# A change to a kernel

A Trainium2 kernel in raw Bass. Each change is traced through the code before it is run; then its result is given, and at the end why.

## The inputs

From the reference program:

~~~python
D_MODEL = 1024
BATCH = 1
SEQ = 2048
DEPTH = 1
DEC_BATCH = 8
DEC_SEQ = 8
PAST_LEN = 4096
PAGE_SIZE = 128
N_MIXERS = 4
W_GRP = D_MODEL // N_MIXERS
D_IN = 9 * W_GRP
LRU_HEADS = 4
LRU_HD = W_GRP // LRU_HEADS
LRU_CONV = 4
LRU_C = 8.0
SCONV_W = 3
S5_CH = 16
S5_GROUPS = W_GRP // S5_CH
S5_STATE = 64
ATT_HEADS = 4
HEAD_DIM = W_GRP // ATT_HEADS
PATTERNS = ((128, 1), (512, 4), (2048, 16))
MAX_WINDOW = 2048
Q_BLK = 128
REL_BUCKETS = 32
REL_MAX_DIST = 2048
N_GROUPS = 4
EXP_PER_GROUP = 8
N_EXPERTS = N_GROUPS * EXP_PER_GROUP
TOP_K = 2
D_EXPERT = 512
MOE_BLK = 128
EPS = 1e-6
NEG = -1e30
kernel_name = 'hybrid_parallel_groups_decode_step'
~~~

The reference program's inputs, by name, type and shape:

~~~text
x_prompt: float32 [1, 2048, 1024]
x_sample: float32 [8, 8, 1024]
c_prompt: float32 [1, 1024]
c_sample: float32 [8, 1024]
state_lru_h: float32 [1, 8, 256]
state_lru_conv: float32 [1, 8, 3, 256]
state_sconv: float32 [1, 8, 2, 256]
state_s5_re: float32 [1, 8, 16, 64]
state_s5_im: float32 [1, 8, 16, 64]
cache_win_k: float32 [1, 8, 2048, 4, 64]
cache_win_v: float32 [1, 8, 2048, 4, 64]
rel_bias: float32 [32, 4]
mod_w: float32 [1, 1024, 6144]
mod_b: float32 [1, 6144]
norm_mix: float32 [1, 1024]
norm_ffn: float32 [1, 1024]
w_in: float32 [1, 1024, 2304]
lru_conv_w: float32 [1, 4, 256]
lru_conv_b: float32 [1, 256]
lru_wa: float32 [1, 4, 64, 64]
lru_ba: float32 [1, 256]
lru_wx: float32 [1, 4, 64, 64]
lru_bx: float32 [1, 256]
lru_lambda: float32 [1, 256]
sconv_w: float32 [1, 3, 256]
s5_log_dt: float32 [1, 16]
s5_a_re: float32 [1, 16, 64]
s5_a_im: float32 [1, 16, 64]
s5_b_re: float32 [1, 16, 64, 16]
s5_b_im: float32 [1, 16, 64, 16]
s5_c_re: float32 [1, 16, 16, 64]
s5_c_im: float32 [1, 16, 16, 64]
s5_d: float32 [1, 256]
s5_glu_w: float32 [1, 256, 512]
s5_glu_b: float32 [1, 512]
q_norm: float32 [1, 64]
k_norm: float32 [1, 64]
out_norm: float32 [1, 1024]
w_out: float32 [1, 1024, 1024]
router_g_w: float32 [1, 1024, 4]
router_g_b: float32 [1, 4]
router_e_w: float32 [1, 1024, 32]
router_e_b: float32 [1, 32]
moe_w_gate: float32 [1, 32, 1024, 512]
moe_w_up: float32 [1, 32, 1024, 512]
moe_w_down: float32 [1, 32, 512, 1024]
~~~

## The kernel

This version passes the check below. Parts that the changes do not touch are left out, as marked.

~~~python
from contextlib import ExitStack
import numpy as np
import concourse.bass as bass
from concourse import mybir
F32 = mybir.dt.float32
I32 = mybir.dt.int32
ALU = mybir.AluOpType
ACT = mybir.ActivationFunctionType
AX = mybir.AxisListType
P = 128
D = 1024
KT = D // P
# ... lines 13 to 72 left out
def build(nc, A, O):
    with ExitStack() as ctx:
# ... lines 75 to 153 left out
        so = take(64)
# ... lines 155 to 211 left out
        w0 = [take(4096, m_at + 3072 + 4096 * n) for n in range(3)]
        w1 = [take(4096, kc_at + 4096 * n) for n in range(3)]
        wg, wu, wd = ([w[n].rearrange("p (k n) -> p k n", k=k) for w in (w0, w1)] for n, k in ((0, KT), (1, KT), (2, 4)))
        assert kc_at + 3 * 4096 <= vc_at + 4096
        yb = take(2 * 1024, vc_at + 6144).rearrange("p (s d) -> p s d", s=2)
        g2p = take(1024, vc_at + 8192)
        fac = take(1024, vc_at + 9216)
        assert vc_at + 8192 + 2048 <= m_at
        top[0] = s5_at
        xg = take(2 * 1024).rearrange("p (s d) -> p s d", s=2)
        xgT = take(2 * 1024).rearrange("p (s k t) -> p s k t", s=2, k=KT)
        gs = take(512)
        hh = take(512)
        hhT = take(512).rearrange("p (k t) -> p k t", k=4)
        tabi = take(P).bitcast(I32)
        blk, two, used, par, wland = (tabi[q:q + 1] for q in range(5))
        wfree = take(NE + 2).bitcast(I32)
        nadd, ngat = wfree[0:1, NE:NE + 1], wfree[0:1, NE + 1:NE + 2]
        tokc = take(2).bitcast(I32)
        cur_at = top[0]
        cur = take(4).bitcast(I32).rearrange("p (s w) -> p s w", s=2)
        curf = take(4, cur_at).rearrange("p (s w) -> p s w", s=2)
        sidx = take(2).bitcast(I32)
        assert top[0] <= h_at
        modw = take(4 * 4096, m_at + 2912).rearrange("p (n k m) -> p n k m", n=4, k=KT)
        rst1 = take(T, m_at)
        cT = take(72, m_at + T).rearrange("p (k b) -> p k b", b=9)
        cS = take(72, hfin_at).rearrange("p (k b) -> p k b", b=9)
        sqb = take(KT * 512, ff_at).rearrange("p (k t) -> p k t", k=KT)
        mrow = take(2 * 512, w_at + 3072 + T).rearrange("p (n m) -> p n m", n=2)
        ssum = take(2 * 512, w_at + 3072 + T + 1024).rearrange("p (n t) -> p n t", n=2)
        modrow = take(2 * 512, v_at).rearrange("p (n m) -> p n m", n=2)
        eps_c = sm[:, 399:400]
        def stage_a(j):
            return sm[:, 40 + 36 * j:76 + 36 * j]
        def stage_b(j):
            return sm[:, 112 + 18 * j:130 + 18 * j]
        def dram(name, shape, dt=F32):
            return nc.dram_tensor(name, shape, dt).ap()
        mod_d = dram("mod_d", (9, 6144))
        z_d = dram("z_d", (12, P, T))
        y5_d = dram("y5_d", (2, P, T))
        mix_d = dram("mix_d", (6, P, T))
        qkT_d = dram("qkT_d", (4, P, T))
        tab_d = dram("tab_d", (4, L1 + L2 + L3))
        sk1_d = dram("sk1_d", (4, P, L1))
        sk2_d = dram("sk2_d", (4, P, L2))
        sk3_d = dram("sk3_d", (4, NS, L3))
        att_d = dram("att_d", (2, TP, 264))
        smp_d = dram("smp_d", (NB, 4, NS, 64))
        h2_d = dram("h2_d", (T, D))
        tok_d = dram("tok_d", (P * NBLK, 4), I32)
        tok_v = tok_d.rearrange("(p b) w -> p b w", p=P)
        def zc(i, *cs):
            return [("z", i, c) for c in (cs or range(5))]
        def tile(i):
            return ([("qkv", i)] if i < NT else []) + ([("qkn", i - 1)] if 1 <= i <= NT else []) + ([("qkt", i - 2)] if i >= 2 else [])
        SCHEDULE = [("mod",), ("norm1",), *zc(0), ("s5par",), *zc(1, 0, 1), ("modp", 0), *zc(1, 2, 3, 4), *zc(2), ("modp", 1), ("s5tab", 0), *zc(3),
                    ("s5prep", 0), *zc(4, 0, 1), ("s5a", 0, 0), *zc(4, 2), ("s5a", 0, 1), *zc(4, 3), ("s5a", 0, 2),
                    *zc(4, 4), *zc(5, 0), ("s5a", 0, 3), *zc(5, 1, 2), ("s5b", 0), *zc(5, 3, 4), *zc(6, 0), ("s5c", 0), ("s5tab", 1),
                    *zc(6, 1, 2, 3, 4), *zc(7, 0), ("s5prep", 1), *zc(7, 1, 2, 3), ("s5a", 1, 0), *zc(7, 4), *zc(8, 0), ("s5a", 1, 1),
                    *zc(8, 1), ("s5a", 1, 2), *zc(8, 2), ("s5a", 1, 3), *zc(8, 3, 4), ("s5b", 1), *zc(9, 0, 1, 2), ("s5c", 1),
                    *zc(9, 3, 4), *zc(10, 0, 1, 2), ("gluy",), *zc(10, 3, 4), ("tabl",), ("glu", 0), *zc(11, 0, 1), ("wq",), *zc(11, 2, 3, 4), ("glu", 1),
                    ("gluo",), ("sqC",), *tile(0), *tile(1), ("tab",), ("outC",), ("Ac", 0), *tile(2), ("outCn",), ("A", 0), ("Aw", 0), ("Ac", 1),
                    *tile(3), ("tabs", 0), ("Ap", 0), ("As", 0), *tile(4), *tile(5), ("A", 1), ("Aw", 1), *tile(6), ("tabs", 1), ("Ap", 1), ("As", 1), *tile(7),
                    ("sqA",), ("B", 0), *tile(8), ("outA",), ("outAn",), *tile(9), ("tabs", 2), ("B", 1), *tile(10), ("sqB",), *tile(11), ("outB",),
                    ("outBn",), *tile(12), *tile(13), ("ldq", 0), *tile(14), ("ldq", 1), *tile(15), ("ldq", 2), *tile(16), *tile(17), *tile(18),
                    ("ldq", 3), ("ldq", 4), ("bar", 1), ("smp",)]
        BLOCKS = []
        for c in range(4):
            for n in range(4 * c, 4 * c + 4):
                k0 = max(n - 1, 0)
                BLOCKS.append((0, c, slice(n * QB, (n + 1) * QB), slice(k0 * QB, (n + 1) * QB), range(k0, n + 1)))
            for r in range(4):
                BLOCKS.append((1, c, slice(r + 4 * QB * c, r + 4 * (QB * (c + 1) - 1) + 1, 4),
                               slice(r, r + 4 * (QB * (c + 1) - 1) + 1, 4), range(4 * r, 4 * r + c + 1)))
        NU = 4 * len(BLOCKS)
        def unit(u):
            pair = [("au", u), ("au", u + 1)] if u % 2 == 0 else []
            return [(f, n) for f, n in [("ao", u - 3), *pair, ("at", u - 1), ("ap", u - 2)] if 0 <= n < NU]
# ... lines 292 to 309 stand in the diff
                   [("n2", i - 1), ("m2", i + 1), ("l", i - 2), ("mx", i + 1), ("xt", i)],
                   [("m3", i + 1)],
                   [("n3", i - 1)],
                   [("pe", i, 0), ("ma", i + 2), ("st", i - 1)],
                   [("mo", i + 1)],
# ... lines 315 to 339 stand in the diff
        B7 = {s: n for n, s in enumerate(s for s in SCHEDULE if s[0] in ("mo", "t", "l", "rk"))}
        SCHEDULE += [("moe",)]
        def batch(b):
            return range(4 * b, min(4 * b + 4, NT))
        TILES = {"A": 10, "s5prep": 4, "s5a": 4, "s5b": 5, "s5c": 8, "outA": 5, "outB": 5, "outC": 5, "glu": 10, "qkt": 1, "tab": 7}
        base = ring_plan(SCHEDULE, TILES)
        RB = 4
        def mx(n):
            return bank[3 + n % RB][:, :]
        def mx_take(pe, n):
            if n >= RB:
                pe.wait_ge(S(f"mx_free{n % RB}"), n // RB)
        DONE = ("s5prep", "s5b", "gluo", "outCn", "As", "outAn", "B", "outBn")
        MIX = [s for s in SCHEDULE if s[0] in DONE]
        def done_before(*step):
            return sum(1 for s in MIX if SCHEDULE.index(s) < SCHEDULE.index(step))
        SUMB = (3, 4, 3, 4, 5)
        AFK = 5
        OUTN = {"outC": 1, "outA": 2, "outB": 3, "sqC": 1, "sqA": 2, "sqB": 3}
        OUTS = {"C": (7, 8), "A": (7, 8), "B": (4, 0)}
        SQRS = {"C": (0, 1), "A": (0, 1), "B": (1, 3)}
        def run(steps):
            for step in SCHEDULE:
                f = steps.get(step[0])
                if f:
                    f(step, *step[1:])
        def barrier(eng):
            def f(step, n):
                eng.sem_inc(S("phase"), 1)
                eng.wait_ge(S("phase"), 5 * n)
                if n == 1:
                    if eng is nc.sync:
                        for name in FIRST[:len(SECOND)]:
                            eng.sem_clear(S(name))
                        eng.drain().then_inc(S("cleared"), 1)
                    eng.wait_ge(S("cleared"), 1)
                    eng.sem_inc(S("second_part"), 1)
            return f
        def rows(i):
            return min(P, T - i * P)
        def entry(eng, row, n, lo=0, hi=1):
            return eng.value_load(row[0:1, bass.ds(n, 1)], min_val=lo, max_val=hi)
        def skipped(eng, signals):
            for name, before, n in signals:
                eng.wait_ge(S(name), before)
                eng.sem_inc(S(name), n)
        def groups(eng, body, signals=None):
            body(0)
            with eng.Fori(1, LAST) as it:
                with eng.If(entry(eng, used, it * 2) > 0):
                    body(it)
                if signals is not None:
                    with eng.Else():
                        skipped(eng, signals(it))
            with eng.If(entry(eng, used, LAST * 2) > 0):
                body(LAST)
            if signals is not None:
                with eng.Else():
                    skipped(eng, signals(LAST))
        block = ctx.enter_context(nc.Block())
        @block.sync
        def _(sp):
            def mod(step):
                sp.dma_start(cT, A["cT"]).then_inc(S("ld_vec"), 16)
                sp.dma_start(vec, A["vec"]).then_inc(S("ld_vec"), 16)
                sp.dma_start(ident, A["ident"]).then_inc(S("ld_ident"), 16)
                sp.dma_start(jmat, A["jmat"]).then_inc(S("ld_ident"), 16)
                def part(c):
                    t0, w = CHUNKS[c]
                    sp.dma_start(hT[:, :, t0:t0 + w], A["xT"][:, :, t0:t0 + w]).then_inc(S(f"ld_x{c}"), 16)
                def weights(n):
                    sp.dma_start(modw[:, n], A["mod_w"][n]).then_inc(S(f"ld_modw{n}"), 16)
                def first(i):
                    sp.dma_start(wz[:, i], A["w_z"][i]).then_inc(S(f"ld_wz{i}"), 16)
                weights(0)
                weights(1)
                part(0)
                weights(2)
                weights(3)
                part(1)
                first(0)
# ... lines 421 to 423 left out
                first(1)
                first(2)
# ... lines 426 to 521 left out
            def smp_out(step, hf):
                sp.wait_ge(S("smp_o"), hf + 1)
                sp.dma_start(smp_d[4 * hf:4 * hf + 4].rearrange("b h s c -> (b h s) c"), so).then_inc(S("st_smp"), 16)
# ... lines 525 to 592 left out
            run({"mod": mod, "modp": modp, "z": z, "wq": wq, "qkv": qkv, "qkt": qkt, "tabl": tabl, "tabs": tab, "ldq": ldq, "bar": bar,
                 "ao": att_out, "so": smp_out, "ma": row_att, "mx": row_in, "xt": row_x, "st": row_out, "grow": grows,
# ... lines 595 to 816 left out
        def _(act):
# ... lines 818 to 999 left out
            def smp_exp(step, hf):
                act.wait_ge(S("smp_max"), hf + 1)
                link(act.activation(spp, sss, ACT.Exp, bias=sst[:, 1:2], accum_out=sst[:, 2:3]))
                act.sem_inc(S("smp_exp"), 1)
            def smp_turned(step, hf, q):
                act.wait_ge(S("smp_pT"), 3 * hf + q + 1)
# ... lines 1006 to 1115 left out
            run({"mod": mod, "s5par": s5par, "norm1": norm1, "z": z, "A": lru, "Aw": decay, "s5c": s5_out, "gluy": gluy,
                 "glu": glu, "sqA": out_sq, "sqB": out_sq, "sqC": out_sq, "outA": out, "outB": out, "outC": out, "qkv": qkv, "qkn": qkn,
                 "qkt": qkt, "bar": bar, "tab": tab, "au": att_exp, "at": att_turned, "sE": smp_exp, "sT": smp_turned,
# ... lines 1119 to 1121 left out
        def _(dve):
# ... lines 1123 to 1513 left out
            def smp_max(step, hf):
                dve.wait_ge(S("ld_ts"), 16 * 17)
                tb = ts[:, 0:2048].rearrange("p (m r) -> p r m", r=16)
                dve.wait_ge(S("smp_s"), 4 * hf + 4)
                if hf:
# ... lines 1519 to 1528 left out
            def smp_out(step, hf):
                dve.wait_ge(S("smp_pv"), 4 * hf + 4)
# ... lines 1531 to 1533 left out
                if hf:
                    dve.wait_ge(S("st_smp"), 16)
                link(dve.tensor_reduce(so, sov.rearrange("p (h c) -> p c h", h=4), AX.X, ALU.add))
                link(TS(so, so, sst[:, 3:4], None, ALU.mult))
# ... lines 1538 to 1777 left out
            run({"modp": modp, "s5par": s5par, "norm1": norm1, "Ac": conv, "Ap": lru, "As": scan, "B": sconv, "s5tab": s5tab,
                 "s5prep": s5prep, "s5a": s5_in, "s5b": s5_turn, "gluy": gluy, "gluo": gluo, "outAn": out, "outBn": out, "outCn": out,
                 "qkv": qkv, "qkn": qkn, "bar": barrier(dve),
                 "au": att_max, "at": att_turned, "ao": att_out, "smp": smp, "sB": smp_max, "so": smp_out, "growv": grows,
# ... lines 1782 to 1784 left out
        def _(pe):
# ... lines 1786 to 1981 left out
            def smp_scores(step, pair, c):
                hf, p = divmod(pair, 2)
# ... lines 1984 to 1988 left out
                if hf and p == 0:
# ... lines 1990 to 2004 left out
            def smp_turn(step, hf, q):
                pe.wait_ge(S("smp_exp"), hf + 1)
# ... lines 2007 to 2011 left out
            def smp_pv(step, pair, part):
                hf = pair // 2
                two = [(b, slice(32 * (b % 4), 32 * (b % 4) + 32)) for b in (2 * pair, 2 * pair + 1)]
                if part == 0:
                    pe.wait_ge(S("smp_pt"), 3 * hf + 3)
# ... lines 2017 to 2165 left out
            run({"modp": modp, "norm1": norm1, "z": z, "A": lru, "s5prep": s5prep, "s5a": s5_in, "s5b": s5_turn, "s5c": s5_out,
                 "glu": glu, "outA": out, "outB": out, "outC": out, "qkv": qkv, "qkt": qkt, "bar": barrier(pe),
                 "tab": tab, "au": att_scores, "at": att_turn, "ap": att_pv, "sS": smp_scores, "sT": smp_turn, "sV": smp_pv,
# ... lines 2169 to 2174 left out
def _table_constants():
# ... lines 2176 to 2182 left out
    for d, n in ((d1, near(d1) * 1), (d2, mid(d2) * 1 + far(d2)), (d3, near(d3) * 1 + mid(d3) + far(d3))):
        oh = (np.arange(BK)[:, None] == _bucket(np.clip(d, 0, None))[None]) * (n > 0)
        add = np.where(n > 0, np.log(np.maximum(n, 1)), NEG)
        out.append(np.concatenate([oh, add[None]], axis=0))
# ... lines 2187 to 2272 left out
~~~

## The check

Each version is built for the chip and then run in the instruction-level simulator with its race detector on. The run must end, and the outputs must be finite and agree with the reference within bounds. A version can fail by a data race, a semaphore race, a deadlock, NaN or inf, wrong values, a read of memory that it has not written, or a refusal by the build. The simulator fills memory that was never written with NaN and refuses most reads of bytes that still belong to an earlier tile. The race detector takes semaphore waits and drains, with what follows from them, as order. Queue order serves between TensorE's matmuls and transposes, except in the row-tile case below; on another engine it does not order a compute instruction's write after an earlier compute instruction's read, whatever the distance. It also counts as data races, when nothing orders them, two engines on one PSUM bank and 32-partition quadrant, reads included; two matmuls from different row tiles of one tiling mode into one bank and quadrant; and two Pool instructions in which different Q7 cores both read or both write the same 16 partitions, the cores being counted from each operand's start partition. A wait on an engine's compute instruction covers its earlier compute instructions. Most reads of SBUF or PSUM bytes last written under another tensor's name are refused, padding included.

## Change 1, to the kernel above

~~~diff
--- before.py
+++ after.py
@@ -292,18 +292,20 @@
         VPART = ((0, 4), (4, 8), (8, 11))
         def sample(u):
             out = []
-            if u in (28, 56):
-                out.append(("so", u // 28 - 1))
-            hf, n = divmod(u, 28)
-            if hf < 2:
-                for f, first in (("sS", 3), ("sV", 18)):
-                    for p in range(2):
-                        if 0 <= n - first - 6 * p < 3:
-                            out.append((f, 2 * hf + p, n - first - 6 * p))
-                if n == 13:
+            for hf in range(2):
+                n = u - 18 * hf
+                if n == 23:
+                    out.append(("so", hf))
+                for p in range(2):
+                    if 0 <= n - 16 - 4 * p < 3:
+                        out.append(("sV", 2 * hf + p, n - 16 - 4 * p))
+                for p in range(2):
+                    if 0 <= n - 3 - 5 * p < 3:
+                        out.append(("sS", 2 * hf + p, n - 3 - 5 * p))
+                if n == 11:
                     out += [("sB", hf), ("sE", hf)]
-                if 15 <= n < 18:
-                    out.append(("sT", hf, n - 15))
+                if 13 <= n < 16:
+                    out.append(("sT", hf, n - 13))
             return out
         def tiles(i, j):
             out = [[("pe", i - 1, 1), ("x", i - 1), ("m1", i + 1)],
@@ -315,25 +317,25 @@
                    [("t", i - 1, 0)],
                    [("t", i - 1, 1)]][j]
             out = [("p", i, j // 4, j % 4)] + out
-            if (i, j) in ((-1, 4), (9, 0)):
+            if (i, j) in ((-1, 4), (11, 0)):
                 out.append(("grow", int(i > 0)))
             out = [s for s in out if s[0] == "grow" or 0 <= s[1] < NT]
-            if (i, j) in ((-1, 4), (10, 2)):
+            if (i, j) in ((-1, 4), (12, 0)):
                 out.append(("growv", int(i > 0)))
-            if (i, j) == (7, 0):
+            if (i, j) == (10, 4):
                 out.append(("rinit",))
-            if (i, j) == (9, 5):
+            if (i, j) == (11, 5):
                 out.append(("pre",))
             return out + ROUTE.get((i, j), [])
         RSTEPS = ["r0", "r1", "r2", "re", "rk", "r3", "r4", "sc"]
         ROUTE = {}
-        for b, i in ((0, 8), (1, 10), (2, 13), (3, 17)):
+        for b, i in ((0, 11), (1, 13), (2, 15), (3, 17)):
             for j, names in ((2, RSTEPS[:1]), (4, RSTEPS[1:2]), (6, RSTEPS[2:4])):
                 ROUTE.setdefault((i, j), []).extend((f, b) for f in names)
             for j, names in ((0, RSTEPS[4:6]), (2, RSTEPS[6:])):
                 ROUTE.setdefault((i + (b < 3), j if b < 3 else 7), []).extend((f, b) for f in names)
         ROUTE.setdefault((NT + 1, 2), []).extend([("w1",)] + [(f, 4) for f in RSTEPS] + [("ut",)])
-        FIRST_ROW = 48
+        FIRST_ROW = 32
         for u in range(FIRST_ROW + 8 * (NT + 4)):
             i, j = divmod(u - FIRST_ROW, 8)
             SCHEDULE += unit(u) + sample(u) + (tiles(i - 2, j) if i >= 0 else [])
~~~

### Trace

1. The diff, hunk by hunk.
 - `sample(u)`: the two sample halves move from an offset of 28 units to one of 18. Steps touched: `sS`, `sB`, `sE`, `sT`, `sV`, `so`. Semaphores: `smp_s`, `smp_max`, `smp_exp`, `smp_pT`, `smp_pt`, `smp_pv`, `smp_o`, `st_smp`. Buffers: `sss`, `spp`, `sst`, `sov`, `so`, `ts`, `smp_d`.
 - `tiles(i, j)`: `grow(1)` goes (9,0) to (11,0), `growv(1)` (10,2) to (12,0), `rinit` (7,0) to (10,4), `pre` (9,5) to (11,5). Buffers: possibly `g2p`, `fac`, `w0`, `tabi`.
 - `ROUTE`: batches 0, 1, 2 start at tile index 11, 13, 15 instead of 8, 10, 13. Batch 3 stays at 17.
 - `FIRST_ROW`: 48 to 32. Row work starts 16 units earlier against attention.

2. Sample order, run by hand.
 - Half 0: `sS(0,·)` at u=3,4,5; `sS(1,·)` at 8,9,10; `sB`,`sE` at 11; `sT` at 13,14,15; `sV(0,·)` at 16,17,18; `sV(1,·)` at 20,21,22; `so` at 23.
 - Half 1: `sS(2,·)` at 21,22,23; `sS(3,·)` at 26,27,28; `sB`,`sE` at 29; `sT` at 31,32,33; `sV(2,·)` at 34,35,36; `sV(3,·)` at 38,39,40; `so` at 41.
 - Each step appears exactly once, so the totals stay the same. `smp_s` must reach 4 before the first `smp_max` and 8 before the second. `smp_pt` must reach 3 and then 6 at part 0 of the `sV` steps.
 - Within a half every producer still precedes its consumer in the schedule.

3. New overlap of the halves on TensorE. The order is now `sV(1,1)`, `sS(2,0)` at u=21; `sV(1,2)`, `sS(2,1)` at 22; `sS(2,2)` at 23. Before, `so(0)` at 28 came before `sS(2,0)` at 31.
 - Can `sS(2,0)` wait on something that needs `sV(1,2)`? The branch `if hf and p == 0:` in `smp_scores` holds that condition, and its body is left out.
 - A wait there on `smp_max`, `smp_exp` or the turned probabilities would be met. Those producers come at u=11 and u=13 to 15.
 - A wait on `smp_o` would be circular. VectorE's `smp_out` waits `S("smp_pv"), 4 * hf + 4`, and the last of those four comes from `sV(1,·)`, which ends after `sS(2,0)`.
 - The printed lines do not say which it is. The score and PV banks are also left out, so the question stays open as a risk of deadlock.

4. Are `sss` and `spp` overwritten too early?
 - `smp_max(1)` is at u=29 on VectorE, after `so(0)` at 23 on the same queue. `smp_out(0)` waits for `smp_pv` >= 4, so TensorE has finished all of half 0 by then, its reads of the turned probabilities included.
 - ScalarE's `smp_exp(1)` waits for `smp_max` >= 2, which therefore follows `smp_out(0)` on VectorE. It writes `spp` and `sst[:, 2:3]` only after half 0 is finished. That closes both.

5. `sst[:, 3:4]` and `so`. `so(0)` at 23 reads `sst[:, 3:4]` through `TS(so, so, sst[:, 3:4], ...)`, before any half-1 VectorE step. `so(1)` at 41 waits `dve.wait_ge(S("st_smp"), 16)`. The store of half 0 is issued by SP at u=23 behind `sp.wait_ge(S("smp_o"), 1)`, with a full increment of 16. The Trainium skill's DMA page states that only the full 16 means landed, and the wait asks for 16. Only one store is in flight before that wait. Closed.

6. Row start against attention.
 - With `FIRST_ROW = 32`, the inner index is I = (u-32)//8 - 2. `("ma", I+2)` stands at j=4, so `ma(i)` is at u = 36+8i: tile 0 at 36, tile 4 at 68, tile 8 at 100, tile 16 at 164.
 - `NU` is 4*32 = 128, with 32 units per chunk. The last `ao` of chunk c is unit 32c+31, scheduled at u = 32c+34: 34, 66, 98, 130.
 - Tile 4c is read at 32c+36, two units later. Can the SP queue then wait for a store that stands behind it? No: every `ao` of the chunk precedes the `ma`.
 - The old start left 18 units where 2 remain, but the order is right at every chunk. The semaphore value in `row_att` is left out; the schedule gives it no reason to be unreachable.

7. Row tile 16 reads the sample output in `smp_d`. `ma(16)` is at u=164 and the last store at 41, so its source precedes it by far.

8. Row start against samples.
 - Before, `m1(0)` was at u=56 and `so(1)` at 56, with `sample(u)` added first. Now `m1(0)` is at u=40 and `so(1)` at 41.
 - That is a one-step inversion on the engine that runs both. `mx(0)` at 41 and `grow(0)` at 44 still follow `so(1)`.
 - The first TensorE row step, `mo(0)`, is at u=45, after the last `sV` at 40 and after `so(1)`. Its place in the bank 7 order is recomputed by `B7`.
 - `m1`'s operands are left out. Nothing printed shows it touching `sov`, `so` or a sample bank.

9. The moved parameter steps, in absolute units.
 - `grow(1)`: old 48+88 = 136, new 32+104 = 136. The same place against attention, whose last `ao` is at 130.
 - `pre`: old 48+93 = 141, new 32+109 = 141. The same.
 - `growv(1)`: old 146, new 144, still after `grow(1)`.
 - `rinit`: old 120, new 132. It stays before batch 0's `r0` at (11,2), u=138.
 - So memory handed over from attention is not claimed earlier. The new tile indices, 11 and 12, lie well before tile 16's `m1` at I=15.

10. Routing inputs.
 - `("l", i - 2)` stands at j=1. Batch 0 needs `l(3)` at I=5 and starts at 11. Batch 1 needs `l(7)` at 9 and starts at 13. Batch 2 needs `l(11)` at 13 and starts at 15. Batch 3 needs `l(15)` at (17,1) and starts at (17,2).
 - The batches do not interleave: 11-12, 13-14, 15-16, 17, then 18.
 - At (11,2) the logits have run to tile 9, against tile 6 before. Would a two-batch logits ring stall? `l(8)` at I=10 would then need batch 0 released. The logits storage is left out, and no printed line shows such a ring. `B7` enumerates `mo`, `t`, `l`, `rk` from `SCHEDULE`, so that order follows the move.

11. Loop end. The range now runs to 32+168 = 200 instead of 216. `unit(u)` needs u up to 130 and `sample` up to 41, so nothing is cut. Inner indices still run from -2 to 18, so `(NT + 1, 2)` = (18,2) is reached.

12. Weighing. No fault is certain from the printed lines. The riskiest new access is the half-1 scores at u=21 ahead of `sV(1,2)`, where the hidden body of `if hf and p == 0` could wait on the half-0 output and lock. Next come a hidden bank shared by scores and PV, and the logits run-ahead. The SBUF side of the overlap is closed by `smp_pv` >= 4 followed by `smp_max` >= 2. The `ma` and routing counts line up exactly with their producers. A pass is the likelier forecast, with deadlock the main alternative.

Verdict before the run: it passes the check (chance of passing: 62 in 100).

### Result

The version passed the check. It also gave the right result on a Trainium2 chip.

## Why change 1 passed

A near version deadlocked:

~~~text
DeadlockException: Deadlock detected!
simulate(): machine quiescent with 7 timeline(s) still parked — deadlock:
  Core 0: SP waits for an instruction of its own.
  The program has branches, so an instruction said to be still to come may never run.
  Core 0: SP is stuck at I-341 (DMACopy, kernel.py:534): st_att1 (Sem190) is 48 and must be >= 64. SP I-343 (DMACopy, kernel.py:523) would add 16, but comes 1 instruction after this wait, on the same engine; 12 more instructions would add to it.
[cut]
~~~

From that version to this one:

~~~diff
--- before.py
+++ after.py
@@ -318,12 +318,12 @@
                    [("t", i - 1, 1)]][j]
             out = [("p", i, j // 4, j % 4)] + out
-            if (i, j) in ((-1, 4), (11, 4)):
+            if (i, j) in ((-1, 4), (11, 0)):
                 out.append(("grow", int(i > 0)))
             out = [s for s in out if s[0] == "grow" or 0 <= s[1] < NT]
-            if (i, j) in ((-1, 4), (12, 4)):
+            if (i, j) in ((-1, 4), (12, 0)):
                 out.append(("growv", int(i > 0)))
             if (i, j) == (10, 4):
                 out.append(("rinit",))
-            if (i, j) == (12, 1):
+            if (i, j) == (11, 5):
                 out.append(("pre",))
             return out + ROUTE.get((i, j), [])
@@ -336,5 +336,5 @@
                 ROUTE.setdefault((i + (b < 3), j if b < 3 else 7), []).extend((f, b) for f in names)
         ROUTE.setdefault((NT + 1, 2), []).extend([("w1",)] + [(f, 4) for f in RSTEPS] + [("ut",)])
-        FIRST_ROW = 28
+        FIRST_ROW = 32
         for u in range(FIRST_ROW + 8 * (NT + 4)):
             i, j = divmod(u - FIRST_ROW, 8)
~~~

The likeliest break is the lead of attention over the row pipeline on the SP queue. `row_att` waits for attention stores that SP issues itself, so each needed `ao` must stand earlier in `SCHEDULE`.

`("ma", i + 2)` at j = 4 puts tile n at `FIRST_ROW` + 8n + 4. The last `ao` of chunk c is unit 32c+31, at 32c+34. With `FIRST_ROW = 32`, tile 4c comes at 32c+36, two units later. With 28 it comes at 32c+32, two units too early.

The near run shows this: `st_att1` is 48 and must be >= 64, and SP I-343, one instruction after the wait, would add the next 16. Three arrivals plus 13 pending make 16, likely four stores for each of the four chunks. 64 is then chunk 0's four, so the parked wait is likely tile 0's. An in-order queue cannot reach a store behind its own wait; this rule comes from the message.

The other differing lines keep `grow(1)` at 136, `growv(1)` at 144 and `pre` at 141, so they follow the shift. `rinit` moves from 128 to 132.

The overlap of sample halves also holds: `smp_pv` >= 4 precedes the second `smp_max`, and `so(1)` waits for `st_smp` 16. The body of `if hf and p == 0:` is left out; the pass shows only that it does not lock.

The trace in hindsight. The forecast was right, for the right cause. Step 6 decided it: 36, 68, 100 against 34, 66, 98. The near run confirms the first pair, with tile 0's wait at 32, two units short of 34.

Step 9's own numbers move `growv(1)` from 146 to 144, still after the last `ao` at 130.

Steps 3, 8 and 10 rested on left-out bodies: the sample score wait, the operands of `m1`, and the logits storage. The pass settles all three for this version, and the correct chip result agrees. Step 6's unseen wait value is now known at one point, 64 on `st_att1`.

To carry over. When a change starts a consumer pipeline earlier and one queue issues both its waits and the stores they wait for, compute the schedule position of each wait against the last store it needs, chunk by chunk.
